# A change to a kernel

A Trainium2 kernel in Tile for eight cores. Each change is traced through the code before it is run; then its result is given, and at the end why.

## The inputs

From the reference program:

~~~python
D_MODEL = 1024
BATCH = 1
SEQ = 256
DEPTH = 2
CHUNK = 64
Q_BLOCK = 128
SSD_HEADS = 16
SSD_HEAD_DIM = 64
SSD_INNER = SSD_HEADS * SSD_HEAD_DIM
SSD_GROUPS = 2
SSD_STATE = 128
SSD_CONV = 4
SSD_CONV_DIM = SSD_INNER + 2 * SSD_GROUPS * SSD_STATE
SB_HEADS = 8
SB_HEAD_DIM = 64
SB_WIDTH = SB_HEADS * SB_HEAD_DIM
MLA_HEADS = 8
MLA_Q_RANK = 256
MLA_KV_RANK = 128
MLA_NOPE = 64
MLA_ROPE = 32
MLA_V = 64
ROPE_THETA = 10000.0
FOX_HEADS = 8
FOX_HEAD_DIM = 64
FOX_WIDTH = FOX_HEADS * FOX_HEAD_DIM
EVEN_IN = SSD_INNER + SSD_CONV_DIM + SSD_HEADS + 3 * SB_WIDTH
EVEN_OUT = SSD_INNER + SB_WIDTH
ODD_IN = MLA_Q_RANK + MLA_KV_RANK + MLA_ROPE + 3 * FOX_WIDTH + FOX_HEADS
ODD_OUT = MLA_HEADS * MLA_V + FOX_WIDTH
MOE_GROUPS = 4
MOE_EXPERTS_PER_GROUP = 4
MOE_EXPERTS = MOE_GROUPS * MOE_EXPERTS_PER_GROUP
MOE_TOP_K = 2
MOE_FF = 256
DEEPNORM_ALPHA = (2.0 * DEPTH) ** 0.25
DEEPNORM_BETA = (8.0 * DEPTH) ** -0.25
LN_EPS = 1e-5
RMS_EPS = 1e-6
N_EVEN = (DEPTH + 1) // 2
~~~

The reference program's inputs, by name, type and shape, before any split over the cores:

~~~text
x: bfloat16 [1, 256, 1024]
ev_w_in: bfloat16 [1, 1024, 4112]
ev_conv_w: bfloat16 [1, 4, 1536]
ev_conv_b: bfloat16 [1, 1536]
ev_dt_bias: bfloat16 [1, 16]
ev_a_log: bfloat16 [1, 16]
ev_d_skip: bfloat16 [1, 16]
ev_norm_g: bfloat16 [1, 1024]
ev_w_out: bfloat16 [1, 1536, 1024]
od_w_in: bfloat16 [1, 1024, 1960]
od_q_norm_g: bfloat16 [1, 256]
od_w_q_up: bfloat16 [1, 256, 768]
od_kv_norm_g: bfloat16 [1, 128]
od_w_kv_up: bfloat16 [1, 128, 1024]
od_f_bias: bfloat16 [1, 8]
od_w_out: bfloat16 [1, 1024, 1024]
ln1_g: bfloat16 [2, 1024]
ln1_b: bfloat16 [2, 1024]
ln2_g: bfloat16 [2, 1024]
ln2_b: bfloat16 [2, 1024]
moe_w_group: bfloat16 [2, 1024, 4]
moe_b_group: bfloat16 [2, 4]
moe_w_expert: bfloat16 [2, 1024, 16]
moe_b_expert: bfloat16 [2, 16]
moe_w_gate: bfloat16 [2, 16, 1024, 256]
moe_w_up: bfloat16 [2, 16, 1024, 256]
moe_w_down: bfloat16 [2, 16, 256, 1024]
~~~

## The kernel

This version passes the check below. Parts that the changes do not touch are left out, as marked.

~~~python
import math
import ml_dtypes
import numpy as np
from concourse import mybir, bass
from concourse.libnrt import PhysicalAddress
from concourse.replica_groups import get_dma_mask_from_physical, logical_to_physical_core_id
AF = mybir.ActivationFunctionType
ALU = mybir.AluOpType
AX = mybir.AxisListType
BF = mybir.dt.bfloat16
F32 = mybir.dt.float32
RG = [list(range(8))]
NEG = -1.0e30
ALPHA = 4.0 ** 0.25
DBG = None
def input_shard_spec():
    c = ("core_a", "core_b", "hbm")
    return {
        "moe_w_gate": (None, c, None, None),
        "moe_w_up": (None, c, None, None),
        "moe_w_down": (None, c, None, None),
        "od_w_q_up": (None, None, c),
        "od_w_kv_up": (None, None, c),
    }
# ... lines 25 to 32 left out
    selg = np.zeros((8, 16, 2, 128), np.float32)
# ... lines 34 to 40 left out
def kernel(tc, ins, outs):
    nc = tc.nc
    V, S, G, T = nc.vector, nc.scalar, nc.gpsimd, nc.tensor
    out = outs[0]
    sel_np, selg_np, rope_np = _consts()
    MSC = 1.0 / math.sqrt(96.0)
    d_sel, d_selg = nc.inline_tensor(sel_np, name="cst_s"), nc.inline_tensor(selg_np, name="cst_g")
    d_rope = nc.inline_tensor(rope_np, name="cst_r")
    ET = mybir.EngineType
    NOSYNC = mybir.DependencyInfo(mybir.DependencyClass.NoSync, mybir.DependencyReason.DATA)
    SYNC = mybir.DependencyInfo(mybir.DependencyClass.Sync, mybir.DependencyReason.DATA)
    def dep(a, b, info=NOSYNC):
        tc.add_manual_dep(a.ins, b.ins.name, info, reason="order")
    phase = {"pre": None, "acts": []}
    def act_set(name):
        p = S.preload_act_table_set(name)
        for a in phase["acts"]:
            dep(p, a)
        phase["pre"], phase["acts"] = p, []
    def A(o, i, func, **kw):
        r = S.activation(o, i, func, **kw)
        if phase["pre"] is not None:
            dep(r, phase["pre"])
        phase["acts"].append(r)
        return r
    opened = {}
    def mm(o, l, r, start, stop):
        q0, n = o.base_partition(), o.shape[0]
        quads = range(q0 // 32, (q0 + n + 31) // 32)
        have = opened.setdefault(o.name, {})
        first = [q for q in quads if q not in have]
        assert not first or len(first) == len(quads)
        i = T.matmul(o, lhsT=l, rhs=r, start=bool(first), stop=stop, skip_group_check=True)
        for q in quads:
            if first:
                have[q] = i
            else:
                dep(i, have[q])
        return i
    with tc.sbuf_pool(name="sb", bufs=1) as pool, tc.sbuf_pool(name="rot", bufs=2) as rot, tc.psum_pool(name="ps", bufs=7) as psp, tc.psum_pool(name="pw", bufs=1) as pwp, tc.manual_schedule(engines={ET.PE, ET.SP}):
        cnt = [0]
        def sb(shape, dt=BF, name=None):
            cnt[0] += 1
            return pool.tile(shape, dt, name=f"{name or 't'}_{cnt[0]}")
        def tmp(shape, dt, tag):
            cnt[0] += 1
            return rot.tile(shape, dt, name=f"{tag}_{cnt[0]}", tag=tag)
        def ps(shape=(128, 512), dt=F32):
            cnt[0] += 1
            return psp.tile(list(shape), dt, name=f"p_{cnt[0]}", tag="bank")
        wt = sb([128, 512], BF, "wt")
        V.memset(wt[:], 0.0)
        pwt = pwp.tile([128, 512], F32, name="pwt")
        def warm(n):
            for _ in range(n):
                T.matmul(pwt[:], lhsT=wt[:, 0:128], rhs=wt[:], start=True, stop=True, skip_group_check=True)
# ... lines 97 to 103 left out
        one_b = sb([128, 128], BF, "one_b")
        G.memset(one_b[:], 1.0)
        def mask(o, src, cmp, fill, sgn):
            G.affine_select(out=o, in_=src, pattern=[[sgn, 128]], compare_op=cmp, fill=fill, base=0, channel_multiplier=-sgn)
        cb = sb([128, 768], BF, "cb")
        ident, neg_strict, neg_causal, neg_causal_r = (cb[:, 128 * i_:128 * i_ + 128] for i_ in range(4))
        TRI = cb[:, 512:768]
        mask(ident, zer[:], ALU.not_equal, 1.0, 1)
        mask(neg_strict, zer[:], ALU.is_gt, NEG, 1)
        mask(TRI[:, 0:128], one_b[:], ALU.is_ge, 0.0, 1)
        G.memset(TRI[:, 128:256], 1.0)
        msk3 = sb([128, 384], BF, "msk3")
        G.memset(msk3[:, 128:256], -NEG)
        mask(msk3[:, 0:128], msk3[:, 128:256], ALU.is_ge, NEG, 1)
        G.tensor_copy(msk3[:, 256:384], msk3[:, 0:128])
        NTRI = sb([128, 256], BF, "NTRI")
        G.memset(NTRI[:, 128:256], -1.0)
        mask(NTRI[:, 0:128], NTRI[:, 128:256], ALU.is_ge, 0.0, -1)
        mask(neg_causal_r, zer[:], ALU.is_ge, NEG, -1)
        fk, fq = sb([128, 256], BF, "fk"), sb([128, 256], BF, "fq")
        G.memset(fk[64:128], 0.0)
        G.memset(fq[64:128], 0.0)
        vcat = sb([128, 2, 128], BF, "vcat")
        identf = sb([128, 128], F32, "identf")
        G.tensor_copy(identf[:], ident)
        sel2 = sb([128, 64], F32, "sel2")
        for q_ in range(2):
            for c_ in range(2):
                b_ = 64 + 32 * q_
                G.tensor_copy(sel2[b_:b_ + 32, 32 * c_:32 * c_ + 32], ident[b_:b_ + 32, b_:b_ + 32])
        neg_chunk_r = sb([128, 128], BF, "ncr")
        G.memset(neg_chunk_r[:], 0.0)
        G.memset(neg_chunk_r[0:64, 64:128], NEG)
        xt = sb([128, 2, 1024], BF, "xt")
        nc.sync.dma_start(out=xt[:, 0], in_=x[0:128])
        nc.sync.dma_start(out=xt[:, 1], in_=x[128:256])
        pid = nc.sync.partition_id()
        W = ins["ev_w_in"][0].rearrange("(k p) f -> p k f", p=128)
        wtm = sb([128, 8, 66], BF, "wtm")
        wcv = pool.tile([128, 3, 8, 128], BF, name="wcv", tag="win")
        wqk = sb([128, 8, 128], BF, "wqk")
        wz = sb([128, 8, 128], BF, "wz")
        nc.sync.dma_start(out=wqk[:, :, 0:64], in_=W[:, :, bass.ds(pid * 64 + 2576, 64)])
        nc.sync.dma_start(out=wqk[:, :, 64:128], in_=W[:, :, bass.ds(pid * 64 + 3088, 64)])
        nc.sync.dma_start(out=wtm[:, :, 64:66], in_=W[:, :, bass.ds(pid * 2 + 2560, 2)])
        nc.sync.dma_start(out=wtm[:, :, 0:64], in_=W[:, :, bass.ds(pid * 64 + 3600, 64)])
        rowv = sb([1, 48], BF, "rowv")
        v1 = sb([61, 128], BF, "v1")
        selt = sb([61, 16], BF, "selt")
        nc.sync.dma_start(out=rowv[:, 0:2], in_=ins["ev_dt_bias"][0:1, bass.ds(pid * 2, 2)])
        nc.sync.dma_start(out=rowv[:, 2:4], in_=ins["ev_a_log"][0:1, bass.ds(pid * 2, 2)])
        nc.sync.dma_start(out=wcv[:, 0], in_=W[:, :, bass.ds(pid * 128 + 1024, 128)])
        nc.sync.dma_start(out=v1[0:48, :], in_=ins["ev_conv_w"][0].rearrange("k (j p) -> (k j) p", p=128))
        nc.sync.dma_start(out=v1[48:60, :], in_=ins["ev_conv_b"][0].rearrange("(j p) -> j p", p=128))
        grp = pid // 4
        nc.sync.dma_start(out=wcv[:, 1], in_=W[:, :, bass.ds(grp * 128 + 2048, 128)])
        nc.sync.dma_start(out=v1[60:61, :], in_=ins["ev_norm_g"][0:1, bass.ds(pid * 128, 128)])
        nc.sync.dma_start(out=selt[:], in_=d_sel[bass.ds(pid, 1)].rearrange("o k m -> (o k) m"))
        nc.sync.dma_start(out=rowv[:, 4:6], in_=ins["ev_d_skip"][0:1, bass.ds(pid * 2, 2)])
        nc.sync.dma_start(out=wcv[:, 2], in_=W[:, :, bass.ds(grp * 128 + 2304, 128)])
        nc.sync.dma_start(out=wz[:], in_=W[:, :, bass.ds(pid * 128, 128)])
        wo0y = pool.tile([128, 8, 1024], BF, name="wo0y", tag="wo")
        wo0s = sb([64, 8, 1024], BF, "wo0s")
        wr = sb([128, 2, 8, 20], BF, "wr")
        br = sb([1, 2, 20], BF, "br")
        mg, mu, md = [], [], []
        for l in range(2):
            mg.append(pool.tile([128, 2, 8, 256], BF, name=f"mg{l}", tag=f"mg{l}"))
            mu.append(pool.tile([128, 2, 8, 256], BF, name=f"mu{l}", tag=f"mu{l}"))
            md.append(pool.tile([128, 2, 2, 1024], BF, name=f"md{l}", tag=f"md{l}"))
        def load_wo0():
            wo = ins["ev_w_out"][0]
            nc.sync.dma_start(out=wo0s[:], in_=wo[1024:1536].rearrange("(k p) f -> p k f", p=64))
            load_wo0y(0)
        def load_wo0y(q):
            r0, r1 = ((0, 2), (2, 4), (4, 7), (7, 8))[q]
            return nc.sync.dma_start(out=wo0y[:, r0:r1], in_=ins["ev_w_out"][0][128 * r0:128 * r1].rearrange("(k p) f -> p k f", p=128))
        def load_router(l):
            r = [nc.sync.dma_start(out=wr[:, l, :, 0:4], in_=ins["moe_w_group"][l].rearrange("(k p) e -> p k e", p=128))]
            nc.sync.dma_start(out=wr[:, l, :, 4:20], in_=ins["moe_w_expert"][l].rearrange("(k p) e -> p k e", p=128))
            nc.sync.dma_start(out=br[:, l, 0:4], in_=ins["moe_b_group"][l:l + 1, :])
            nc.sync.dma_start(out=br[:, l, 4:20], in_=ins["moe_b_expert"][l:l + 1, :])
            return r
        def load_gu(l, es=(0, 1), part=0):
            r = []
            for e in es:
                if part in (0, 1):
                    r.append(nc.sync.dma_start(out=mg[l][:, e], in_=ins["moe_w_gate"][l, e].rearrange("(k p) f -> p k f", p=128)))
                if part in (0, 2):
                    r.append(nc.sync.dma_start(out=mu[l][:, e], in_=ins["moe_w_up"][l, e].rearrange("(k p) f -> p k f", p=128)))
            return r
        def load_md(l, es=(0, 1)):
            r = []
            for e in es:
                r.append(nc.sync.dma_start(out=md[l][:, e], in_=ins["moe_w_down"][l, e].rearrange("(k p) f -> p k f", p=128)))
            return r
        v2 = sb([67, 128], BF, "v2")
        selg = sb([16, 2, 128], BF, "selg")
        def late_loads(part):
            r = []
            for n, nm in enumerate(("ln1_g", "ln1_b", "ln2_g", "ln2_b")):
                if (n < 3) == (part == 1):
                    continue
                r.append(nc.sync.dma_start(out=v2[16 * n:16 * n + 16, :], in_=ins[nm][:, :].rearrange("l (k p) -> (l k) p", p=128)))
            if part == 0:
                return r
            r.append(nc.sync.dma_start(out=v2[64:66, :], in_=ins["od_q_norm_g"][0].rearrange("(k p) -> k p", p=128)))
            r.append(nc.sync.dma_start(out=v2[66:67, :], in_=ins["od_kv_norm_g"][0].rearrange("(k p) -> k p", p=128)))
            r.append(nc.sync.dma_start(out=selg[:], in_=d_selg[bass.ds(pid, 1)].rearrange("o e j m -> (o e) j m")))
            return r
        load_wo0()
        o1024 = sb([128, 128], BF, "o1024")
        G.memset(o1024[:], 1.0 / 1024)
        o256 = sb([128, 128], BF, "o256")
        G.memset(o256[:], 1.0 / 256)
        o128 = sb([128, 128], BF, "o128")
        G.memset(o128[:], 1.0 / 128)
        eps = sb([128, 2], F32, "eps")
        G.memset(eps[:, 0:1], 1e-5)
        G.memset(eps[:, 1:2], 1e-6)
        def dbg(name, ap):
            if DBG == name:
                t = sb(list(ap.shape), BF, "dbg")
                V.tensor_copy(t[:], ap)
                n = 1
                for s_ in ap.shape[1:]:
                    n *= s_
                o = out.tensor if False else out[0]
                nc.sync.dma_start(out=o.flatten()[0:ap.shape[0] * n].rearrange("(p f) -> p f", f=n), in_=t[:])
                return True
        for q in range(1, 4):
            G.memset(orr[q][:], 0.0)
        xT = sb([128, 8, 256], BF, "xT")
        for a in range(2):
            for h in range(2):
                p = ps([128, 4, 128], BF)
                for k in range(4):
                    T.transpose(p[:, k, :], xt[:, a, (4 * h + k) * 128:(4 * h + k + 1) * 128], ident)
                if h == 0:
                    V.tensor_copy(xT[:, 0:4, a * 128:a * 128 + 128], p[:])
                else:
                    A(xT[:, 4:8, a * 128:a * 128 + 128], p[:], AF.Copy)
        if dbg("xT", xT[:].rearrange("p k t -> p (k t)")):
            return
        xo = sb([128, 8, 32], F32, "xo")
        G.tensor_copy(xo[:], xT[:, :, bass.ds(nc.gpsimd.partition_id() * 32, 32)])
        def bt(ap):
            return ap.unsqueeze(1).to_broadcast([128, 8, 32])
        def bt4(ap):
            return ap.unsqueeze(1).to_broadcast([128, 4, 32])
        def kk(tiles, k):
            return tiles[k // 4][:, k % 4, :]
        def bk(ap, n):
            return ap.unsqueeze(2).to_broadcast([128, n, 32])
        def v3(p, lo=0):
            return p[:, lo:lo + 256].rearrange("p (k t) -> p k t", t=32)
        pqk = ps()
        for k in range(8):
            mm(pqk[:, 0:256], wqk[:, k], xT[:, k], k == 0, k == 7)
        q0 = sb([64, 256], BF, "q0")
        V.tensor_scalar(q0[:], pqk[0:64, 0:256], 0.125, None, op0=ALU.mult)
        k0 = sb([64, 256], BF, "k0")
        A(k0[:], pqk[64:128, 0:256], AF.Copy)
# ... lines 267 to 271 left out
        pv = ps()
        mm(pv[:, 16:20], one_b[0:1, :], rowv[:, 0:4], True, True)
        hvf = sb([128, 4], F32, "hvf")
        V.tensor_copy(hvf[:], pv[:, 16:20])
        def softplus_cols(xb, shape, name):
            m = sb(shape, F32, name + "m")
            V.tensor_scalar(m[:], xb, 40.0, None, op0=ALU.min)
            A(m[:], m[:], AF.Exp)
            l = sb(shape, F32, name + "l")
            A(l[:], m[:], AF.Ln, bias=1.0)
            o = sb(shape, F32, name + "o")
            V.tensor_tensor(o[:], l[:], xb, op=ALU.max)
            return o
# ... lines 285 to 287 left out
        def proj(ct):
            for k in range(8):
                mm(pcv[ct][:, 0:256], wcv[:, ct, k], xT[:, k], k == 0, k == 7)
        def zlogits(p, last):
            mm(p[:, 0:256], k0[:, 0:128], q0[:], True, False)
            mm(p[:, 0:128], ident, neg_strict, False, last)
            mm(p[:, 256:384], k0[:, 128:256], q0[:, 128:256], True, False)
            mm(p[:, 256:384], ident, neg_strict, False, last)
# ... lines 296 to 313 left out
        zc = pool.tile([128, 384], F32, name="zc", tag="zc")
        V.tensor_scalar(zc[:], pz1[:, 0:384], 40.0, None, op0=ALU.min)
        A(zc[:], zc[:], AF.Exp)
        lz = pool.tile([128, 384], F32, name="lz", tag="lz")
# ... lines 318 to 333 left out
        L = pool.tile([128, 2, 384], BF, name="L", tag="xq0")
        pl = ps()
# ... lines 336 to 356 left out
        def then(i):
            dep(i, chain[-1])
            chain.append(i)
        Ls = []
        for h in range(2):
            seg = pool.tile([128, 384], F32, name=f"seg{h}", tag=("zc", "lz")[h])
# ... lines 363 to 387 left out
        if dbg("sbo", sbo[:]):
            return
        def bcast(o, i, pat, kind, **kw):
            with tc.collective(replica_groups=RG, shared_outs=[o], sems=1) as cc:
                inc = cc.remote_dma_broadcast_einops(o, i, remote_sem=cc.sems[0], **{kind: pat}, **kw)
                cc.wait_inc(cc.sems[0], 16, acquire=[o])
        def bcasts(oi, pat, kind):
            with tc.collective(replica_groups=RG, shared_outs=[o for o, _ in oi], sems=len(oi)) as cc:
                for j, (o, i) in enumerate(oi):
                    cc.remote_dma_broadcast_einops(o, i, remote_sem=cc.sems[j], **{kind: pat})
                for j, (o, i) in enumerate(oi):
                    cc.wait_inc(cc.sems[j], 16, acquire=[o])
        sr = sb([64, 8, 32], BF, "sr")
        bcast(sr[:], sbo[:], "R p (S t) -> S p R t", "rearrange")
        act_set("silu_and_others")
        BT = sb([128, 256], BF, "BT")
        o2 = A(BT[:], pcv[1][:, 256:512], AF.Silu, bias=cvc[:, 9:10])
        CT = sb([128, 256], BF, "CT")
        o3 = A(CT[:], pcv[2][:, 256:512], AF.Silu, bias=cvc[:, 14:15])
        dep(o3, o2)
        xsT = sb([128, 256], BF, "xsT")
        o1 = A(xsT[:], xcv[:], AF.Silu, bias=cvc[:, 4:5])
        dep(o1, o3)
        pz = ps()
        def proj_z(k0_, k1_):
            for k in range(k0_, k1_):
                mm(pz[:, 0:256], wz[:, k], xT[:, k], k == 0, k == 7)
        proj_z(0, 5)
        pcb = ps()
        dep(load_wo0y(2), mm(pcb[:, 0:256], BT[:, 0:128], CT[:], True, True), SYNC)
        late_loads(1)
        mm(pcb[:, 256:384], BT[:, 128:256], CT[:, 128:256], True, True)
        xsd = sb([128, 2, 128], BF, "xsd")
        pt = ps([128, 2, 128], BF)
        for a in range(2):
            T.transpose(pt[:, a, :], xsT[:, a * 128:a * 128 + 128], ident)
        xdi = A(xsd[:], pt[:], AF.Copy)
        xsf = sb([128, 256], F32, "xsf")
        dep(A(xsf[:], xcv[:], AF.Silu, bias=cvc[:, 4:5]), xdi)
        proj_z(5, 8)
        sz = sb([128, 256], F32, "sz")
        A(sz[:], pz[:, 0:256], AF.Silu)
        def pos_half(h):
            for d in range(4 * h, 4 * h + 4):
                for r in range(8):
                    mm(pos[:, 32 * d:32 * d + 32], wo0s[:, r, d * 128:d * 128 + 128], sr[:, r, :], r == 0, r == 7)
        pos = ps()
        M = pool.tile([128, 2, 384], BF, name="M", tag="xq1")
        py = ps()
        for h in range(2):
            V.tensor_tensor(M[:, h], L[:, h], pcb[:, 0:384], op=ALU.mult)
        for h in range(2):
            mm(py[64 * h:64 * h + 64, 0:256], xsd[:, 0, 64 * h:64 * h + 64], M[:, h, 0:256], True, False)
            mm(py[64 * h:64 * h + 64, 128:256], xsd[:, 1, 64 * h:64 * h + 64], M[:, h, 256:384], False, True)
        pos_half(0)
        pos_half(1)
        y2 = sb([128, 256], F32, "y2")
        V.scalar_tensor_tensor(y2[:], xsf[:], cvc[:, 20:21], py[:, 0:256], op0=ALU.mult, op1=ALU.add)
        yz = sb([128, 256], F32, "yz")
        yzi = V.tensor_tensor(yz[:], y2[:], sz[:], op=ALU.mult)
        if dbg("yz", yz[:]):
            return
        y3 = sb([128, 3, 256], BF, "y3")
        A(y3[:, 2], yz[:], AF.Square)
        y3i = V.tensor_scalar(y3[:, 0], yz[:], cvc[:, 15:16], None, op0=ALU.mult)
        V.scalar_tensor_tensor(y3[:, 1], yz[:], cvc[:, 15:16], y3[:, 0], op0=ALU.mult, op1=ALU.subtract)
        act_set("natural_log_exp_and_others")
        yr = sb([128, 3, 8, 32], BF, "yr")
        bcast(yr[:], y3[:], "R p c (S t) -> S p c R t", "rearrange")
        dep(load_wo0y(3), y3i, SYNC)
        def layer_norm(pre, gcol, bcol, name, last=False, after=None, nw=5, pxf=False):
            p, pm_ = ps(), ps()
            for h in range(2):
                st = tmp([128, 4, 2, 32], BF, f"sq{h}")
                sqi = A(st[:, :, 1, :], pre[h][:], AF.Square)
                if after is not None:
                    dep(sqi, after)
                V.tensor_copy(st[:, :, 0, :], pre[h][:])
                for k in range(4):
                    mm(p[:, 0:64], o1024[:], st[:, k].rearrange("p c t -> p (c t)"), h + k == 0, h + k == 4)
                for k in range(4):
                    mm(pm_[:, 0:32], o1024[:], st[:, k, 0, :], h + k == 0, h + k == 4)
            warm(3 if last else nw)
            m2 = tmp([128, 32], F32, "m2")
            A(m2[:], p[:, 0:32], AF.Square)
            var = tmp([128, 32], F32, "var")
            vi = V.tensor_tensor(var[:], p[:, 32:64], m2[:], op=ALU.subtract)
            A(var[:], var[:], AF.Ln, bias=eps[:, 0:1])
            rs = tmp([128, 32], F32, "rs")
            A(rs[:], var[:], AF.Exp, scale=-0.5)
            u, u3, xb, xf = ([tmp([128, 4, 32], dt_, f"{nm}{h}") for h in range(2)] for nm, dt_ in (("u", F32), ("u3", F32), ("xb", BF), ("xf", F32)))
            gv = [bk(vec[:, gcol + 4 * h:gcol + 4 * h + 4], 4) for h in range(2)]
            bv = [bk(vec[:, bcol + 4 * h:bcol + 4 * h + 4], 4) for h in range(2)]
            ui = V.tensor_tensor(u[1][:], pre[1][:], bt4(pm_[:, 0:32]), op=ALU.subtract)
            dep(vi, ui)
            dep(V.tensor_tensor(u[0][:], pre[0][:], bt4(pm_[:, 0:32]), op=ALU.subtract), vi)
            G.tensor_tensor(u[1][:], u[1][:], gv[1], op=ALU.mult)
            V.tensor_tensor(u[0][:], u[0][:], gv[0], op=ALU.mult)
            prev = None
            for o_, i_, w_, op_ in [(u3[h], u[h], bt4(rs[:]), ALU.mult) for h in range(2)] + [(xb[h], u3[h], bv[h], ALU.add) for h in range(2)]:
                cur = V.tensor_tensor(o_[:], i_[:], w_, op=op_)
                if prev is not None:
                    dep(cur, prev)
                prev = cur
            if last:
                return None, xb
            for h in range(2):
                (G if pxf and h else V).tensor_tensor(xf[h][:], u3[h][:], bv[h], op=ALU.add)
            return xf, xb
        def lo_part(xf, xb):
            lo = [tmp([128, 4, 32], BF, f"lo{h}") for h in range(2)]
            for h in (1, 0):
                V.tensor_tensor(lo[h][:], xf[h][:], xb[h][:], op=ALU.subtract)
            return lo
        warm(5)
        t2 = sb([128, 8, 32], F32, "t2")
        V.scalar_tensor_tensor(t2[:], xo[:], ALPHA, v3(pos), op0=ALU.mult, op1=ALU.add)
        poh = [ps(), ps()]
        def outp(h, rs_, ds_=range(4)):
            first = None
            for d in ds_:
                for r in rs_:
                    i_ = mm(poh[h][:, 64 * d:64 * d + 64], wo0y[:, r, (4 * h + d) * 128:(4 * h + d) * 128 + 128], yr[:, 0:2, r, :], r == 0, r == 7)
                    first = first or i_
            return first
# ... lines 513 to 518 left out
        rr = sb([128, 32], F32, "rr")
        A(rr[:], pss[:, 0:32], AF.Ln, bias=eps[:, 1:2])
        rrs = sb([128, 32], F32, "rrs")
        A(rrs[:], rr[:], AF.Exp, scale=-0.5)
        outp(1, range(7), (0, 1))
        outp(0, (7,))
        outp(1, range(7), (2, 3))
        outp(1, (7,))
        pv2 = ps()
        mm(pv2[:, 0:67], v2[:], ident[0:67, 0:67], True, True)
        vec = sb([128, 67], F32, "vec")
        A(vec[:], pv2[:, 0:67], AF.Copy)
        warm(1)
        pre, t0, t1 = ([tmp([128, 4, 32], F32, f"{nm}{h}") for h in range(2)] for nm in ("pre", "t0", "t1"))
        po3 = [poh[h][:, 0:256].rearrange("p (d c t) -> p d c t", d=4, c=2) for h in range(2)]
        for h in range(2):
            t0i = A(t0[h][:], po3[h][:, :, 1, :], AF.Copy)
            t1i = V.tensor_tensor(t1[h][:], po3[h][:, :, 0, :], t0[h][:], op=ALU.add)
            if h == 1:
                dep(prei, t1i)
            V.tensor_tensor(t1[h][:], t1[h][:], bt4(rrs[:]), op=ALU.mult)
            prei = V.tensor_tensor(pre[h][:], t1[h][:], t2[:, 4 * h:4 * h + 4], op=ALU.add)
        xf, xb = layer_norm(pre, 0, 16, "l1", after=t0i, nw=7)
        Wd = ins["od_w_in"][0].rearrange("(k p) f -> p k f", p=128)
        wsh = pool.tile([128, 8, 416], BF, name="wsh", tag="win")
        wfq = sb([128, 8, 128], BF, "wfq")
        wfv = sb([128, 8, 65], BF, "wfv")
        wqu = sb([128, 2, 128], BF, "wqu")
        wkv = sb([128, 128], BF, "wkv")
        fb = sb([1, 1], BF, "fb")
        rope = sb([128, 256], F32, "rope")
        ropo = sb([128, 32], F32, "ropo")
        G.memset(rope[0:64, :], 1.0)
        def load_od():
            r = [nc.sync.dma_start(out=wsh[:], in_=Wd[:, :, 0:416])]
            r.append(nc.sync.dma_start(out=wfq[:, :, 0:64], in_=Wd[:, :, bass.ds(pid * 64 + 416, 64)]))
            nc.sync.dma_start(out=wfq[:, :, 64:128], in_=Wd[:, :, bass.ds(pid * 64 + 928, 64)])
            nc.sync.dma_start(out=wfv[:, :, 0:64], in_=Wd[:, :, bass.ds(pid * 64 + 1440, 64)])
            nc.sync.dma_start(out=wfv[:, :, 64:65], in_=Wd[:, :, bass.ds(pid * 1 + 1952, 1)])
            nc.sync.dma_start(out=wqu[:, :, 0:96], in_=ins["od_w_q_up"][0].rearrange("(k p) f -> p k f", p=128))
            nc.sync.dma_start(out=wkv[:], in_=ins["od_w_kv_up"][0])
            nc.sync.dma_start(out=fb[:], in_=ins["od_f_bias"][0:1, bass.ds(pid, 1)])
            nc.sync.dma_start(out=rope[64:128, :], in_=d_rope[:, :])
            nc.sync.dma_start(out=ropo[64:128, :], in_=d_rope[:, bass.ds(pid * 32, 32)])
            return r
        wo1b = []
        def load_wo1(h):
            if not wo1b:
                wo1b.append(pool.tile([128, 8, 1024], BF, name="wo1", tag="wo"))
            wo = ins["od_w_out"][0]
            a, c = h // 2, h % 2
            return [nc.sync.dma_start(out=wo1b[0][64 * a:64 * a + 64, 4 * c:4 * c + 4], in_=wo[512 * a + 256 * c:512 * a + 256 * c + 256].rearrange("(k p) f -> p k f", p=64))]
        def moe(l, xf, xb):
            xr = [pool.tile([128, 8, 2, 32], BF, name=f"xr{l}{h}", tag=f"xr{h}") for h in range(4)]
            bcasts([(xr[h][:], xb[h // 2][:, 2 * (h % 2):2 * (h % 2) + 2, :]) for h in range(4)], "R p k t -> S p R k t", "repeat")
            lo = lo_part(xf, xb)
            pl = ps()
            mm(pl[0:32, 0:20], one_b[0:1, 0:32], br[:, l, :], True, False)
            for k in range(8):
                mm(pl[0:32, 0:20], kk(xb, k), wr[:, l, k, :], False, False)
            warm(2 - l)
            for k in range(8):
                rlast = mm(pl[0:32, 0:20], kk(lo, k), wr[:, l, k, :], False, k == 7)
            for i_ in load_gu(l, (1,), 2) + load_md(l, (0,)):
                dep(i_, rlast, SYNC)
            lg = pl
            sc = tmp([32, 16], F32, "sc")
            V.tensor_reduce(sc[:, 0:1], lg[0:32, 0:4], axis=AX.X, op=ALU.max)
            V.tensor_scalar(sc[:, 1:2], sc[:, 0:1], -1.0, None, op0=ALU.mult)
            ge = tmp([32, 4], F32, "ge")
            A(ge[:], lg[0:32, 0:4], AF.Exp, bias=sc[:, 1:2], accum_out=sc[:, 2:3])
            pen = tmp([32, 4], F32, "pen")
            V.tensor_scalar(pen[:], lg[0:32, 0:4], sc[:, 0:1], NEG, op0=ALU.is_lt, op1=ALU.mult)
            el = tmp([32, 4, 4], F32, "el")
            V.tensor_tensor(el[:], lg[0:32, 4:20].rearrange("p (g e) -> p g e", e=4), pen[:].unsqueeze(2).to_broadcast([32, 4, 4]), op=ALU.add)
            elf = el[:].rearrange("p g e -> p (g e)")
            V.max(sc[:, 8:16], elf)
            V.tensor_scalar(sc[:, 3:4], sc[:, 8:9], -1.0, None, op0=ALU.mult)
            ee = tmp([32, 16], F32, "ee")
            A(ee[:], elf, AF.Exp, bias=sc[:, 3:4])
            ew = tmp([32, 16], F32, "ew")
            V.scalar_tensor_tensor(ew[:], elf, sc[:, 9:10], ee[:], op0=ALU.is_ge, op1=ALU.mult, accum_out=sc[:, 4:5])
            V.tensor_tensor(sc[:, 5:6], sc[:, 4:5], sc[:, 2:3], op=ALU.mult)
            V.reciprocal(sc[:, 6:7], sc[:, 5:6])
            gt = tmp([32, 16], BF, "gt")
            V.tensor_scalar(gt[:], ew[:], sc[:, 6:7], None, op0=ALU.mult)
            act_set("silu_and_others")
            hid = tmp([128, 4, 256], BF, "hid")
            gb = tmp([128, 2, 256], BF, "gb")
            held = []
            for e in range(2):
                for f in range(2):
                    p = ps()
                    for h in range(4):
                        if e == 0 and f == 1 and h == 3:
                            pgt = ps([16, 32], BF)
                            pgi = T.transpose(pgt[:], gt[:], ident[0:32, 0:32])
                            for i_ in load_md(l, (1,)) + (load_od() if l == 0 else []):
                                dep(i_, pgi, SYNC)
                            gT = tmp([16, 32], BF, "gT")
                            V.tensor_copy(gT[:], pgt[:])
                            gr = tmp([16, 8, 32], BF, "gr")
                            bcast(gr[:], gT[:], "R e t -> S e R t", "repeat")
                        elif e == 1 and f == 0 and h == 2:
                            pgb = ps()
                            for j in range(2):
                                mm(pgb[:, 256 * j:256 * j + 256], selg[:, j, :], gr[:].rearrange("e r t -> e (r t)"), True, True)
                            A(gb[:].rearrange("p j t -> p (j t)"), pgb[:], AF.Copy)
                        for w_, o_ in ((mg, p[:, 0:256]), (mu, p[:, 256:512])):
                            for k in range(2):
                                mm(o_, w_[l][:, e, 2 * h + k, f * 128:f * 128 + 128], xr[h][:, :, k, :], h + k == 0, h + k == 4)
                    sg = pool.tile([128, 256], BF, name=f"sg{l}{e}{f}", tag=f"sg{e}{f}")
                    A(sg[:], p[:, 0:256], AF.Silu)
                    held.append((e, f, p, sg))
                    if e == 0:
                        continue
                    for ee_, ff, p_, sg_ in held:
                        s2 = tmp([128, 256], BF, "s2")
                        V.tensor_tensor(s2[:], p_[:, 256:512], gb[:, ee_, :], op=ALU.mult)
                        V.tensor_tensor(hid[:, 2 * ee_ + ff, :], sg_[:], s2[:], op=ALU.mult)
                    held = []
            yss, yys = [], []
            for hq in range(2):
                nb = 2 * hq + 2
                pp = [ps() for _ in range(nb)]
                def dst_(i):
                    return pp[i // 2][:, 256 * (i % 2):256 * (i % 2) + 256] if hq == 0 else pp[i][:, 0:256]
                for kf in ((0, 1, 2), (3,)) if hq == 0 else (range(4),):
                    for i in range(4):
                        d = hq * 4 + i
                        for f in kf:
                            mm(dst_(i), md[l][:, f // 2, f % 2, d * 128:d * 128 + 128], hid[:, f, :], f == 0, f == 3)
                for q in range(2):
                    qq = 2 * hq + q
                    w = (2, 2, 3, 1)[qq]
                    ys = pool.tile([128, 8, w, 32], BF, name=f"ys{l}{qq}", tag=f"ys{qq}")
                    yy = pool.tile([128, 8, w, 32], BF, name=f"yy{l}{qq}", tag=f"yy{qq}")
                    if hq == 0:
                        dst = ys[:].rearrange("p s d t -> p d s t")
                        src = pp[q][:].rearrange("p (d s t) -> p d s t", d=2, t=32)
                        if q == 0:
                            V.tensor_copy(dst, src)
                        else:
                            A(dst, src, AF.Copy)
                    else:
                        for d2 in range(w):
                            src = pp[3 * q + d2][:, 0:256].rearrange("p (s t) -> p s t", t=32)
                            if (q + d2) % 2 == 0:
                                V.tensor_copy(ys[:, :, d2, :], src)
                            else:
                                A(ys[:, :, d2, :], src, AF.Copy)
                    yss.append(ys)
                    yys.append(yy)
            bcasts([(yys[q][:], yss[q][:]) for q in range(4)], "R p S d t -> S p R d t", "rearrange")
            act_set("natural_log_exp_and_others")
            pre = []
            for h in range(2):
                pm = ps()
                warm(h)
                for q in range(2):
                    c0, c1 = ((0, 64), (64, 128), (0, 96), (96, 128))[2 * h + q]
                    for r in range(8):
                        yin = mm(pm[:, c0:c1], ident, yys[2 * h + q][:, r].rearrange("p d t -> p (d t)"), r == 0, r == 7)
                        if l + h + q + r == 0:
                            for i_ in load_wo1(0) + load_wo1(1):
                                dep(i_, yin, SYNC)
                pre.append(tmp([128, 4, 32], F32, f"pre{h}"))
                V.scalar_tensor_tensor(pre[h][:], xf[h][:], ALPHA, pm[:, 0:128].rearrange("p (k t) -> p k t", t=32), op0=ALU.mult, op1=ALU.add)
            warm(1)
            return layer_norm(pre, 32 + 8 * l, 48 + 8 * l, f"l2{l}", last=l == 1, pxf=l == 0)
        xf, xb = moe(0, xf, xb)
        wkp = sb([128, 8, 128], BF, "wkp")
        for q_ in range(2):
# ... lines 692 to 696 left out
        xrs = [pool.tile([128, 4, 8, 32], BF, name=f"xq{h}", tag=f"xq{h}") for h in range(2)]
        bcasts([(xrs[h][:], xb[h][:]) for h in range(2)], "R p k t -> S p k R t", "repeat")
        def xrk(k):
            return xrs[k // 4][:, k % 4]
        xlo = lo_part(xf, xb)
        pc = ps()
        pkp = ps()
        for xp in (xb, xlo):
            for c in range(3):
                for k in range(8):
                    mm(pc[:, 32 * c:32 * c + 32], wsh[:, k, c * 128:c * 128 + 128], kk(xp, k), False, xp is xlo and k == 7)
        for xp in (xb, xlo):
            for k in range(8):
                mm(pkp[:, 0:32], wkp[:, k, :], kk(xp, k), False, xp is xlo and k == 7)
        sqc = sb([128, 96], BF, "sqc")
        A(sqc[:], pc[:, 0:96], AF.Square)
# ... lines 713 to 715 left out
        for c in range(3):
            V.tensor_scalar(pcg[:, c, :], pc[:, 32 * c:32 * c + 32], vec[:, 64 + c:65 + c], None, op0=ALU.mult)
        pst = ps()
        for c in range(2):
            mm(pst[:, 32 * c:32 * c + 32], o256[:], sqc[:, 0:32], c == 0, False)
            mm(pst[:, 32 * c:32 * c + 32], o256[:], sqc[:, 32:64], False, True)
        mm(pst[:, 64:96], o128[:], sqc[:, 64:96], True, True)
        pfm = ps()
        def fm_half(a, ks=range(8)):
            for k in ks:
                mm(pfm[:, 65 * a:65 * a + 65], xrk(k)[:, 4 * a:4 * a + 4, :].rearrange("p r t -> p (r t)"), wfv[:, k, :], k == 0, k == 7)
            if ks[-1] == 7:
                mm(pfm[:, 65 * a + 64:65 * a + 65], one_b[0:1, :], fb[:], False, True)
        fm_half(0, range(4))
        fm_half(1, range(4))
        mm(pkp[64:128, 128:160], sel2[64:128, :], ka[64:128, :], False, True)
        fm_half(0, range(4, 8))
        rl = sb([128, 96], F32, "rl")
        A(rl[:], pst[:, 0:96], AF.Ln, bias=eps[:, 1:2])
        rq = sb([128, 96], F32, "rq")
        A(rq[:], rl[:], AF.Exp, scale=-0.5)
        fm_half(1, range(4, 8))
        pfq = ps()
# ... lines 739 to 754 left out
        cr = [sb([128, n, 8, 32], BF, "cr") for n in (4, 2, 2)]
        bcasts([(cr[0][:], cs[0][:]), (cr[1][:], cs[1][:, 0:2]), (cr[2][:], cs[1][:, 2:4])], "R p c t -> S p c R t", "repeat")
        def crv(h, c):
            return (cr[h + c // 2][:, c % 2] if h else cr[0][:, c]).rearrange("p r t -> p (r t)")
        fm3 = pfm[:, 0:130].rearrange("p (a d) -> p a d", d=65)
        fl = fm3[:, :, 64:65]
        fe = sb([128, 2, 1], F32, "fe")
        fei = V.tensor_scalar(fe[:], fl, -1.0, 40.0, op0=ALU.mult, op1=ALU.min)
        dep(clo, fei)
        A(fe[:], fe[:], AF.Exp)
        lp, sp = sb([128, 2, 1], F32, "flp"), sb([128, 2, 1], F32, "fsp")
        A(lp[:], fe[:], AF.Ln, bias=1.0)
        sph = sb([128, 2, 2, 1], BF, "sph")
        V.scalar_tensor_tensor(sph[:, 0], fl, -1.0, lp[:], op0=ALU.mult, op1=ALU.max)
        V.scalar_tensor_tensor(sp[:], fl, -1.0, lp[:], op0=ALU.mult, op1=ALU.max)
        sphi = V.tensor_tensor(sph[:, 1], sp[:], sph[:, 0], op=ALU.subtract)
        A(fk[0:64], pfq[64:128, 0:256], AF.Copy)
        V.tensor_scalar(fq[0:64], pfq[0:64, 0:256], 0.125, None, op0=ALU.mult)
        dep(V.tensor_copy(vcat[:, :, 64:128], fm3[:, :, 0:64]), sphi)
        LO, HI = slice(0, 128), slice(128, 256)
        def scores(b, q, k, negr, part):
            n = 128 * (part + 1)
            mm(b[:, 0:n], q[:, HI if part else LO], k[:, 0:n], False, False)
            mm(b[:, n - 128:n], ident, negr, False, True)
        def rowmax(b, part):
            mx = tmp([128, 1], F32, f"mx{part}")
            return mx, V.tensor_reduce(mx[:], b[:, 0:128 * (part + 1)], axis=AX.X, op=ALU.max, negate=True)
        def expsum(b, part, mx):
            n = 128 * (part + 1)
            e = tmp([128, n], BF, f"e{part}")
            sm = tmp([128, 1], F32, f"sm{part}")
            i = A(e[:], b[:, 0:n], AF.Exp, bias=mx[:], accum_out=sm[:])
            rc = tmp([128, 1], F32, f"rc{part}")
            return e, rc, (i, V.reciprocal(rc[:], sm[:]))
        def fcum(b, part):
            for hl in range(2):
                spb = [sph[:, hl, a, 0:1].to_broadcast([128, 128]) for a in range(2)]
                if part:
                    mm(b[:, 0:256], spb[0], TRI, False, False)
                    mm(b[:, 128:256], spb[1], TRI[:, 0:128], False, False)
                else:
                    mm(b[:, 0:128], spb[0], TRI[:, 0:128], False, False)
# ... lines 797 to 832 left out
        def turn(p, o, x, part):
            for b_ in range(part + 1):
                T.transpose(p[:, 128 * (o + b_):128 * (o + b_) + 128], e[x, part][:, 128 * b_:128 * b_ + 128], ident)
        def apply(o, x, part):
            for b_ in range(part + 1):
                i = mm(o, vcat[:, b_, :], et[x, part][:, 128 * b_:128 * b_ + 128], False, b_ == part)
            return i
# ... lines 840 to 844 left out
        def rowscale(part):
            mm(prc[part][:, 0:128], rc["m", part][:, 0:1].to_broadcast([128, 128]), identf[:], False, True)
            A(rcb[:, HI if part else LO], prc[part][0:64, 0:128], AF.Copy)
# ... lines 848 to 892 left out
        xf, xb = layer_norm(pre, 8, 24, "l3", nw=7)
        xf, xb = moe(1, xf, xb)
# ... lines 895 to 920 left out
~~~

## The check

Each version is built for the chip and then run in the instruction-level simulator with its race detector on. The run must end, and the outputs must be finite and agree with the reference within bounds. A version can fail by a data race, a semaphore race, a deadlock, NaN or inf, wrong values, a read of memory that it has not written, or a refusal by the build. The simulator fills memory that was never written with NaN and refuses most reads of bytes that still belong to an earlier tile. Tile gives a tile its slot at its first write; tiles of one tag take their slots in the order in which the code first writes them, while other ready work may be reordered; a deadlock over slots is found when the kernel is built.

## Change 1, to the kernel above

~~~diff
--- before.py
+++ after.py
@@ -165,7 +165,8 @@
         wo0y = pool.tile([128, 8, 1024], BF, name="wo0y", tag="wo")
         wo0s = sb([64, 8, 1024], BF, "wo0s")
         wr = sb([128, 2, 8, 20], BF, "wr")
-        br = sb([1, 2, 20], BF, "br")
+        br = sb([128, 2, 20], BF, "br")
+        G.memset(br[:], 0.0)
         mg, mu, md = [], [], []
         for l in range(2):
             mg.append(pool.tile([128, 2, 8, 256], BF, name=f"mg{l}", tag=f"mg{l}"))
@@ -181,8 +182,8 @@
         def load_router(l):
             r = [nc.sync.dma_start(out=wr[:, l, :, 0:4], in_=ins["moe_w_group"][l].rearrange("(k p) e -> p k e", p=128))]
             nc.sync.dma_start(out=wr[:, l, :, 4:20], in_=ins["moe_w_expert"][l].rearrange("(k p) e -> p k e", p=128))
-            nc.sync.dma_start(out=br[:, l, 0:4], in_=ins["moe_b_group"][l:l + 1, :])
-            nc.sync.dma_start(out=br[:, l, 4:20], in_=ins["moe_b_expert"][l:l + 1, :])
+            nc.sync.dma_start(out=br[0:1, l, 0:4], in_=ins["moe_b_group"][l:l + 1, :])
+            nc.sync.dma_start(out=br[0:1, l, 4:20], in_=ins["moe_b_expert"][l:l + 1, :])
             return r
         def load_gu(l, es=(0, 1), part=0):
             r = []
@@ -198,7 +199,10 @@
                 r.append(nc.sync.dma_start(out=md[l][:, e], in_=ins["moe_w_down"][l, e].rearrange("(k p) f -> p k f", p=128)))
             return r
         v2 = sb([67, 128], BF, "v2")
-        selg = sb([16, 2, 128], BF, "selg")
+        selg = sb([128, 2, 128], BF, "selg")
+        G.memset(selg[:], 0.0)
+        gr = sb([128, 8, 32], BF, "gr")
+        G.memset(gr[:], 0.0)
         def late_loads(part):
             r = []
             for n, nm in enumerate(("ln1_g", "ln1_b", "ln2_g", "ln2_b")):
@@ -209,7 +213,7 @@
                 return r
             r.append(nc.sync.dma_start(out=v2[64:66, :], in_=ins["od_q_norm_g"][0].rearrange("(k p) -> k p", p=128)))
             r.append(nc.sync.dma_start(out=v2[66:67, :], in_=ins["od_kv_norm_g"][0].rearrange("(k p) -> k p", p=128)))
-            r.append(nc.sync.dma_start(out=selg[:], in_=d_selg[bass.ds(pid, 1)].rearrange("o e j m -> (o e) j m")))
+            r.append(nc.sync.dma_start(out=selg[0:16], in_=d_selg[bass.ds(pid, 1)].rearrange("o e j m -> (o e) j m")))
             return r
         load_wo0()
         o1024 = sb([128, 128], BF, "o1024")
@@ -545,7 +549,8 @@
         wfv = sb([128, 8, 65], BF, "wfv")
         wqu = sb([128, 2, 128], BF, "wqu")
         wkv = sb([128, 128], BF, "wkv")
-        fb = sb([1, 1], BF, "fb")
+        fb = sb([128, 1], BF, "fb")
+        G.memset(fb[:], 0.0)
         rope = sb([128, 256], F32, "rope")
         ropo = sb([128, 32], F32, "ropo")
         G.memset(rope[0:64, :], 1.0)
@@ -557,7 +562,7 @@
             nc.sync.dma_start(out=wfv[:, :, 64:65], in_=Wd[:, :, bass.ds(pid * 1 + 1952, 1)])
             nc.sync.dma_start(out=wqu[:, :, 0:96], in_=ins["od_w_q_up"][0].rearrange("(k p) f -> p k f", p=128))
             nc.sync.dma_start(out=wkv[:], in_=ins["od_w_kv_up"][0])
-            nc.sync.dma_start(out=fb[:], in_=ins["od_f_bias"][0:1, bass.ds(pid, 1)])
+            nc.sync.dma_start(out=fb[0:1, :], in_=ins["od_f_bias"][0:1, bass.ds(pid, 1)])
             nc.sync.dma_start(out=rope[64:128, :], in_=d_rope[:, :])
             nc.sync.dma_start(out=ropo[64:128, :], in_=d_rope[:, bass.ds(pid * 32, 32)])
             return r
@@ -571,36 +576,38 @@
         def moe(l, xf, xb):
             xr = [pool.tile([128, 8, 2, 32], BF, name=f"xr{l}{h}", tag=f"xr{h}") for h in range(4)]
             bcasts([(xr[h][:], xb[h // 2][:, 2 * (h % 2):2 * (h % 2) + 2, :]) for h in range(4)], "R p k t -> S p R k t", "repeat")
+            def four(v, k):
+                return kk(v, k).unsqueeze(1).to_broadcast([128, 4, 32])
             lo = lo_part(xf, xb)
             pl = ps()
-            mm(pl[0:32, 0:20], one_b[0:1, 0:32], br[:, l, :], True, False)
+            mm(pl[:, 0:20], one_b[:], br[:, l, :], True, False)
             for k in range(8):
-                mm(pl[0:32, 0:20], kk(xb, k), wr[:, l, k, :], False, False)
+                mm(pl[:, 0:20], four(xb, k), wr[:, l, k, :], False, False)
             warm(2 - l)
             for k in range(8):
-                rlast = mm(pl[0:32, 0:20], kk(lo, k), wr[:, l, k, :], False, k == 7)
+                rlast = mm(pl[:, 0:20], four(lo, k), wr[:, l, k, :], False, k == 7)
             for i_ in load_gu(l, (1,), 2) + load_md(l, (0,)):
                 dep(i_, rlast, SYNC)
             lg = pl
-            sc = tmp([32, 16], F32, "sc")
-            V.tensor_reduce(sc[:, 0:1], lg[0:32, 0:4], axis=AX.X, op=ALU.max)
+            sc = tmp([128, 16], F32, "sc")
+            V.tensor_reduce(sc[:, 0:1], lg[0:128, 0:4], axis=AX.X, op=ALU.max)
             V.tensor_scalar(sc[:, 1:2], sc[:, 0:1], -1.0, None, op0=ALU.mult)
-            ge = tmp([32, 4], F32, "ge")
-            A(ge[:], lg[0:32, 0:4], AF.Exp, bias=sc[:, 1:2], accum_out=sc[:, 2:3])
-            pen = tmp([32, 4], F32, "pen")
-            V.tensor_scalar(pen[:], lg[0:32, 0:4], sc[:, 0:1], NEG, op0=ALU.is_lt, op1=ALU.mult)
-            el = tmp([32, 4, 4], F32, "el")
-            V.tensor_tensor(el[:], lg[0:32, 4:20].rearrange("p (g e) -> p g e", e=4), pen[:].unsqueeze(2).to_broadcast([32, 4, 4]), op=ALU.add)
+            ge = tmp([128, 4], F32, "ge")
+            A(ge[:], lg[0:128, 0:4], AF.Exp, bias=sc[:, 1:2], accum_out=sc[:, 2:3])
+            pen = tmp([128, 4], F32, "pen")
+            V.tensor_scalar(pen[:], lg[0:128, 0:4], sc[:, 0:1], NEG, op0=ALU.is_lt, op1=ALU.mult)
+            el = tmp([128, 4, 4], F32, "el")
+            V.tensor_tensor(el[:], lg[0:128, 4:20].rearrange("p (g e) -> p g e", e=4), pen[:].unsqueeze(2).to_broadcast([128, 4, 4]), op=ALU.add)
             elf = el[:].rearrange("p g e -> p (g e)")
             V.max(sc[:, 8:16], elf)
             V.tensor_scalar(sc[:, 3:4], sc[:, 8:9], -1.0, None, op0=ALU.mult)
-            ee = tmp([32, 16], F32, "ee")
+            ee = tmp([128, 16], F32, "ee")
             A(ee[:], elf, AF.Exp, bias=sc[:, 3:4])
-            ew = tmp([32, 16], F32, "ew")
+            ew = tmp([128, 16], F32, "ew")
             V.scalar_tensor_tensor(ew[:], elf, sc[:, 9:10], ee[:], op0=ALU.is_ge, op1=ALU.mult, accum_out=sc[:, 4:5])
             V.tensor_tensor(sc[:, 5:6], sc[:, 4:5], sc[:, 2:3], op=ALU.mult)
             V.reciprocal(sc[:, 6:7], sc[:, 5:6])
-            gt = tmp([32, 16], BF, "gt")
+            gt = tmp([128, 16], BF, "gt")
             V.tensor_scalar(gt[:], ew[:], sc[:, 6:7], None, op0=ALU.mult)
             act_set("silu_and_others")
             hid = tmp([128, 4, 256], BF, "hid")
@@ -611,14 +618,13 @@
                     p = ps()
                     for h in range(4):
                         if e == 0 and f == 1 and h == 3:
-                            pgt = ps([16, 32], BF)
-                            pgi = T.transpose(pgt[:], gt[:], ident[0:32, 0:32])
+                            pgt = ps()
+                            pgi = mm(pgt[:, 0:32], gt[:].unsqueeze(1).to_broadcast([128, 8, 16]), ident[:, 0:32], True, True)
                             for i_ in load_md(l, (1,)) + (load_od() if l == 0 else []):
                                 dep(i_, pgi, SYNC)
                             gT = tmp([16, 32], BF, "gT")
-                            V.tensor_copy(gT[:], pgt[:])
-                            gr = tmp([16, 8, 32], BF, "gr")
-                            bcast(gr[:], gT[:], "R e t -> S e R t", "repeat")
+                            V.tensor_copy(gT[:], pgt[0:16, 0:32])
+                            bcast(gr[0:16], gT[:], "R e t -> S e R t", "repeat")
                         elif e == 1 and f == 0 and h == 2:
                             pgb = ps()
                             for j in range(2):
@@ -725,7 +731,7 @@
             for k in ks:
                 mm(pfm[:, 65 * a:65 * a + 65], xrk(k)[:, 4 * a:4 * a + 4, :].rearrange("p r t -> p (r t)"), wfv[:, k, :], k == 0, k == 7)
             if ks[-1] == 7:
-                mm(pfm[:, 65 * a + 64:65 * a + 65], one_b[0:1, :], fb[:], False, True)
+                mm(pfm[:, 65 * a + 64:65 * a + 65], one_b[:], fb[:], False, True)
         fm_half(0, range(4))
         fm_half(1, range(4))
         mm(pkp[64:128, 128:160], sel2[64:128, :], ka[64:128, :], False, True)
~~~

### Trace

**Step 1. The hunks.**
- H1: `br` goes from `[1, 2, 20]` to `[128, 2, 20]`, with `G.memset(br[:], 0.0)`.
- H2: the bias DMAs in `load_router` now name `br[0:1, l, ...]`.
- H3: `selg` grows to 128 rows and is cleared. `gr` becomes one `[128, 8, 32]` tile in `pool`, cleared, instead of a `tmp` tile per layer.
- H4: the `selg` DMA goes to `selg[0:16]`.
- H5, H6: `fb` grows to 128 rows, is cleared, and its DMA names `fb[0:1, :]`.
- H7: the router logits fill 128 PSUM rows through `four(...)`; `sc`, `ge`, `pen`, `el`, `ee`, `ew` and `gt` become 128 rows.
- H8: the transpose of `gt` becomes a matmul into an F32 bank; `bcast` writes `gr[0:16]`.
- H9: the bias matmul into `pfm` uses all of `one_b` and `fb`.

**Step 2. `br`: who writes it, and is the sum right?**
`mm(pl[:, 0:20], one_b[:], br[:, l, :], True, False)` contracts over 128 rows. The memset covers all 128 x 40 elements, and row 0 then receives columns 0:4 and 4:20 for each l. `load_router` is defined after the memset, so any call is traced after it, and Tile orders each DMA behind the memset because they overlap. Row 0 contributes 1.0 times the bias and rows 1 to 127 contribute 0. The calls of `load_router` are in left-out lines. The sum equals the old one-row product.

**Step 3. The stationary operand `four(v, k)`.**
`kk(v, k)` is `tiles[k // 4][:, k % 4, :]`, shape [128, 32]. After `unsqueeze(1)` and `to_broadcast` it is [128, 4, 32], with steps 0 and 1 along the partition. k=0 takes tile 0, slice 0; k=5 takes tile 1, slice 1; k=7 takes tile 1, slice 3. It supplies 4 x 32 = 128 columns, which matches the 128 rows of `pl[:, 0:20]`. Partitions come from dim 0, and later dims are element steps, as the Trainium skill's SBUF page requires.

Could a zero step be refused on the weight side? The kernel already passes `sph[:, hl, a, 0:1].to_broadcast([128, 128])` as `lhsT`. Three-dimensional matmul operands appear as `yr[:, 0:2, r, :]`, though on the moving side. A multi-dimensional `lhsT` is not visible among the printed calls, so a little builder risk stays open. The ISA operand form described on that page does hold several step/count pairs.

**Step 4. The flags of `pl`.**
In `mm`, `q0 = 0` and `n = 128`, so `quads` is 0..3. On the first call `have` is empty, so `first` holds four entries, the assertion holds and `start` is True. The next sixteen calls name the same four quadrants, so `first` is empty and `start` is False. Per the PSUM page, the first matmul clears the bank's `has_written` bits over all written quadrants and later ones add. The number of addends is 1 + 8 + 8, as before. Row m holds token m mod 32.

**Step 5. The router arithmetic on 128 rows.**
Every row of `lg[0:128, 0:20]` is written, so `tensor_reduce`, the `Exp` with `accum_out`, `V.max` and `reciprocal` read no stale row. Rows 32 to 127 repeat the finite values of rows 0 to 31. The pointer scalars `sc[:, 0:1]`, `sc[:, 6:7]` and `sc[:, 9:10]` also have 128 rows. `pen[:].unsqueeze(2).to_broadcast([128, 4, 4])` matches `el`. Only one tensor input of the `el` addition is in PSUM. An SBUF tile reserves its bytes on all partitions, so widening the rows adds no bytes per partition.

**Step 6. The matmul that replaces the transpose.**
`gt[:].unsqueeze(1).to_broadcast([128, 8, 16])` gives 128 columns, column m being expert m mod 16. With `ident[:, 0:32]`, out[m, n] is the sum over p of gt[p, m mod 16] times ident[p, n], which is gt[n, m mod 16]. Rows 32 to 127 of `gt` meet zeros in those 32 columns, and they are finite, so no NaN arises. Rows 0..15 are the wanted transpose: (0, 0) is gt[0, 0], (7, 12) is gt[12, 7], (15, 31) is gt[31, 15]. A bf16 value times 1.0 is exact in F32, and the copy to `gT` returns the same bf16.

`pgt = ps()` takes one `bank` slot, as the old smaller tile did. The `mm` returns `pgi`, so `dep(i_, pgi, SYNC)` still has an object to use. The output is F32, as a non-transpose matmul needs on trn2.

**Step 7. `gr` in both layers: can a peer overwrite it too early?**
Previously layers 0 and 1 had their own `rot` slots; now both broadcasts write `gr[0:16]`. The question is whether a peer's layer-1 write can pass a core's layer-0 read in `mm(pgb[...], selg[:, j, :], gr[:]...)`.

A peer's layer-1 `gT` comes from its layer-1 `xb`, which needs `yys` of layer 0 from all eight cores. Each core's `yss` comes from `hid`, which multiplies by `gb`, which is read from `pgb`, which is written by the matmuls that read `gr`. So every layer-0 read of `gr` precedes every layer-1 send, across cores, through `cc.wait_inc(cc.sems[j], 16, acquire=[o])`. The layer-1 write cannot overtake it. That reuse closes on data flow.

**Step 8. The memset of `gr` against the first remote write.**
The same chain does not carry the Pool memset, since nothing that a core sends before layer 0's `gr` depends on it. What orders it is `shared_outs=[o]` in `bcast`, which declares the local destination. Tile's collectives send ready signals for which peers wait, and the memset is an earlier write to the same tile, so the ready signal has to follow it. The memset also comes early in the trace, long before `moe`. This rests on Tile's handshake rather than on a printed increment, and is the most exposed access.

**Step 9. The widened `pgb` contraction.**
`gr[:]` is now 128 rows by 256 columns and `selg[:, j, :]` is 128 x 128. Rows 16..127 are zero in both from the memsets; the remote write and the `selg` DMA touch rows 0..15 only. Zero times zero adds nothing. The DMA source `(o e) j m` is [16, 2, 128], equal to `selg[0:16]`. `_consts` is partly left out, but its shape line `(8, 16, 2, 128)` is printed.

**Step 10. `fb`.**
The memset stands before `load_od`, which runs inside `moe(0, ...)`. `fb[0:1, :]` is [1, 1]. `mm(pfm[:, 65 * a + 64:...], one_b[:], fb[:], False, True)` adds the bias once, since rows 1..127 are zero. The output slice is unchanged, so `opened` behaves as before.

**Step 11. Queues and space.**
The four memsets wait on no DMA, so the SP queue's waits for them form no cycle. `gr` occupies 512 bytes once in `pool` and leaves 1024 in `rot`; there is no growth.

**Step 12. Weighing.**
No printed line leads to a fault. The riskiest new access is the remote write into the locally cleared, reused `gr[0:16]`. It is closed by `shared_outs=[o]` for the memset and by the chain `gr`, `gb`, `hid`, `yss`, `yys` for the reuse. The remaining doubt is the builder's acceptance of a three-dimensional `lhsT`. The forecast is a pass.

Verdict before the run: it passes the check (chance of passing: 83 in 100).

### Result

The version was refused by the build.

~~~text
AssertionError: matmul: the stationary operand (lhsT) lowers to [[128, 128], [0, 4], [1, 32]], which must be a [K, M] pattern with exactly one free dimension (got 3 dims including the partition dim); slice or rearrange lhsT so its free dims merge (the compiler back end: "RHS AP can only have one free dimension")
~~~

## Trying a fix

The message names a stationary operand `[[128, 128], [0, 4], [1, 32]]`: 128 partitions, then four copies at step 0 and 32 tokens at step 1. `four(xb, k)` builds it by `unsqueeze(1).to_broadcast([128, 4, 32])`, which the router calls pass as `lhsT`. The repeat cannot merge: after token 31 a single step of 1 would reach element 32, while the copy returns to element 0. `sph[...].to_broadcast([128, 128])` differs, having one free dimension. Later, `gt[:].unsqueeze(1).to_broadcast([128, 8, 16])` makes the same slip with pairs `[0, 8], [1, 16]`. A repair can store the repeats, so that 128 consecutive elements form the columns. Copying on VectorE before the matmuls keeps the change's 128 logit rows and full-width matmuls; returning to 32 columns would undo them.

~~~diff
--- before.py
+++ after.py
@@ -577,14 +577,19 @@
             xr = [pool.tile([128, 8, 2, 32], BF, name=f"xr{l}{h}", tag=f"xr{h}") for h in range(4)]
             bcasts([(xr[h][:], xb[h // 2][:, 2 * (h % 2):2 * (h % 2) + 2, :]) for h in range(4)], "R p k t -> S p R k t", "repeat")
-            def four(v, k):
-                return kk(v, k).unsqueeze(1).to_broadcast([128, 4, 32])
+            def four(v):
+                w4 = tmp([128, 8, 128], BF, "w4")
+                for h in range(2):
+                    V.tensor_copy(w4[:, 4 * h:4 * h + 4, :].rearrange("p k (c t) -> p k c t", t=32), v[h][:].unsqueeze(2).to_broadcast([128, 4, 4, 32]))
+                return w4
+            xb4 = four(xb)
             lo = lo_part(xf, xb)
+            lo4 = four(lo)
             pl = ps()
             mm(pl[:, 0:20], one_b[:], br[:, l, :], True, False)
             for k in range(8):
-                mm(pl[:, 0:20], four(xb, k), wr[:, l, k, :], False, False)
+                mm(pl[:, 0:20], xb4[:, k, :], wr[:, l, k, :], False, False)
             warm(2 - l)
             for k in range(8):
-                rlast = mm(pl[:, 0:20], four(lo, k), wr[:, l, k, :], False, k == 7)
+                rlast = mm(pl[:, 0:20], lo4[:, k, :], wr[:, l, k, :], False, k == 7)
             for i_ in load_gu(l, (1,), 2) + load_md(l, (0,)):
                 dep(i_, rlast, SYNC)
@@ -608,6 +613,6 @@
             V.tensor_tensor(sc[:, 5:6], sc[:, 4:5], sc[:, 2:3], op=ALU.mult)
             V.reciprocal(sc[:, 6:7], sc[:, 5:6])
-            gt = tmp([128, 16], BF, "gt")
-            V.tensor_scalar(gt[:], ew[:], sc[:, 6:7], None, op0=ALU.mult)
+            gt = tmp([128, 128], BF, "gt")
+            V.tensor_scalar(gt[:].rearrange("p (c e) -> p c e", e=16), ew[:].unsqueeze(1).to_broadcast([128, 8, 16]), sc[:, 6:7], None, op0=ALU.mult)
             act_set("silu_and_others")
             hid = tmp([128, 4, 256], BF, "hid")
@@ -620,5 +625,5 @@
                         if e == 0 and f == 1 and h == 3:
                             pgt = ps()
-                            pgi = mm(pgt[:, 0:32], gt[:].unsqueeze(1).to_broadcast([128, 8, 16]), ident[:, 0:32], True, True)
+                            pgi = mm(pgt[:, 0:32], gt[:], ident[:, 0:32], True, True)
                             for i_ in load_md(l, (1,)) + (load_od() if l == 0 else []):
                                 dep(i_, pgi, SYNC)
~~~

Each `xb4[:, k, :]`, each `lo4[:, k, :]` and `gt[:]` now has one free dimension of 128 elements at step 1, with the columns the change intended. The two slots of tag `w4` take 4096 bytes per partition, and the wider `gt` slots add 448 in all. Left-out tiles keep the SBUF total uncertain. Layer 1 reuses the `w4` slots after layer 0's matmuls, which form no cycle. The handshake over `gr[0:16]` remains the other risk; a pass is likelier. Chance of passing: 77 in 100.

The patched version was refused by the build.

~~~text
ValueError: Not enough space for pool "rot" with 30.875 kb per partition, max_allocated=0 in MemoryType.SB. There was 27.84375 kb per partition left
Pool allocated at kernel.py:80
~~~

### A second try, on top of the first

The first fault appears gone: the build passes the stationary operands and now stops at space, which the first patch overspent. Pool `rot` needs 30.875 kb per partition; 27.84375 kb were left, so 3.03125 kb are missing. Tag `w4` holds two slots of 8 x 128 bf16 elements, 4 kb; the widened `gt` adds 2 x 224 bytes, 0.4375 kb. Without `w4`, `rot` needs 26.875 kb and fits. The copies therefore need existing bytes. Tags `xq0` and `xq1` of `pool` already reserve 4 x 8 x 32 bf16 elements each, exactly one copy's 2048 bytes. Their printed tenants are `L` and `M`, last read before `moe(0, ...)`, and `xrs`, which is filled after it and read before `moe(1, ...)`. Placing one copy under each tag adds nothing and keeps the 128-row router.

~~~diff
--- before.py
+++ after.py
@@ -577,12 +577,12 @@
             xr = [pool.tile([128, 8, 2, 32], BF, name=f"xr{l}{h}", tag=f"xr{h}") for h in range(4)]
             bcasts([(xr[h][:], xb[h // 2][:, 2 * (h % 2):2 * (h % 2) + 2, :]) for h in range(4)], "R p k t -> S p R k t", "repeat")
-            def four(v):
-                w4 = tmp([128, 8, 128], BF, "w4")
+            def four(v, j):
+                w4 = pool.tile([128, 8, 128], BF, name=f"w4{l}{j}", tag=f"xq{j}")
                 for h in range(2):
                     V.tensor_copy(w4[:, 4 * h:4 * h + 4, :].rearrange("p k (c t) -> p k c t", t=32), v[h][:].unsqueeze(2).to_broadcast([128, 4, 4, 32]))
                 return w4
-            xb4 = four(xb)
+            xb4 = four(xb, 0)
             lo = lo_part(xf, xb)
-            lo4 = four(lo)
+            lo4 = four(lo, 1)
             pl = ps()
             mm(pl[:, 0:20], one_b[:], br[:, l, :], True, False)
~~~

`pool` keeps its size, and `rot` falls to 26.875 kb against 27.84375 kb. The first writes run `L`, `M`, layer 0's copies, `xrs`, layer 1's copies, each after the previous tenant's printed reads, so no slot cycle appears. `xrs` is written by peers, whose sends must follow the release of the copies, as they followed that of `L` and `M`. A left-out tenant of these tags or a fault later in the build remains possible; a pass is likelier. Chance of passing: 82 in 100.

The patched version passed the check.

The pass confirms that stored repeats are accepted as `lhsT` and that the copies fit under `xq0` and `xq1`; the patched version was not run on a chip. It cures the fault and gives up no part of the change. In exchange, eight VectorE copies are added, two per call of `four`, and the router matmuls wait for them. No run tested the `gt` hunk alone. The printed code shows no other place to mend.

## Why change 1 failed

The rule that decides the case comes from the message: a stationary operand must have exactly one free dimension. The SBUF page's general operand form, one start address with several step/count pairs, is wider than what the build accepts as `lhsT`. Before the change, `kk(xb, k)` and `kk(lo, k)` were single runs of 32 elements, and `gt` reached TensorE through `T.transpose` as a plain 16-column tile.

The second refusal belonged to the first try, not to the change. A tag reserves its largest tile once for each of its `bufs`, here those of its pool, and the pools share what is left of a partition. A new tag in `rot` therefore costs twice its tile, while a tile no larger than a tag's present one costs nothing, provided that the uses of its tenants follow one another.

On a chip. The build refuses this version, so no program exists and nothing reaches a chip.

The trace in hindsight. Step 3 went wrong. It counted 4 x 32 = 128 columns and noted that a multi-dimensional `lhsT` "is not visible among the printed calls", then leaned on the SBUF page's general operand form.

Its precedent was no match: `sph[:, hl, a, 0:1].to_broadcast([128, 128])` has a single free dimension of step 0, and `yr[:, 0:2, r, :]` is a moving operand. Step 3 had already named the steps 0 and 1, but it never asked whether they merge. The passing kernel flattens `xrk(k)[:, 4 * a:4 * a + 4, :]` with `rearrange` before using it as weights.

Step 6 checked the arithmetic of the broadcast `gt` and never asked about its shape as weights. Step 12 named the right doubt but ranked it below the remote write into `gr`, and its sentence that no printed line leads to a fault is false: the printed `four` and the broadcast of `gt` both do. The patched version keeps that remote write and the reuse of `gr`, and it passed.

To carry over. When a matmul's weights become a broadcast or strided view, write out the lowered step/count pairs of `lhsT` and check that all free dimensions merge into one. A single zero-step dimension, or a multi-dimensional moving operand, is no precedent.
